# Transformer block: gated convolution mixing, causal attention and gated feed-forward network

A Trainium2 kernel in Tile, and a series of changes to it. Each change is traced through the code, then its result is given.

The kernel normalises 1040 token rows, transposes them into `xnT`, and runs a list of dense items through the class `Dense`, whose `step` advances the open item by one of its 24 steps. Each fp32 operand of a product is split into an F32R high part, mostly made on Activation, and a low part, made on DVE or Pool, and the partial products are summed in PSUM banks. The main loop interleaves two attention generators, `stage1` and `stage2`, with dense steps by a cost account, and later phases project, normalise and run the feed-forward part. Pools are opened and closed as phases change, with `reuse_waits="tile"`, and tile dependencies order the engines. `in_program_order` adds scheduling edges that keep the instructions of each listed engine, DMAs apart, in traced order.

## The inputs

The reference program's inputs, by name, type and shape:

~~~text
x: float32 [1, 1024, 1024]
meta_tokens: float32 [16, 1024]
g_pre_mix: float32 [1, 1024]
w_in: float32 [1, 1024, 8192]
conv_w_mix: float32 [1, 3, 1024]
w_proj_conv: float32 [1, 1024, 1024]
w_proj_attn: float32 [1, 1024, 1024]
b_gate: float32 [1, 2, 1024]
w_out: float32 [1, 1024, 1024]
g_post_mix: float32 [1, 1024]
g_pre_ffn: float32 [1, 1024]
w_up_gate: float32 [1, 1024, 5632]
conv_w_ffn: float32 [1, 3, 2816]
w_down: float32 [1, 2816, 1024]
g_post_ffn: float32 [1, 1024]
~~~

## The kernel

This version passes the check below. Parts that the changes do not touch are left out, as marked.

~~~python
from contextlib import ExitStack
import concourse.bass as bass
import concourse.tile as tile
from concourse import mybir
from concourse.masks import make_identity
from concourse._compat import with_exitstack
F32 = mybir.dt.float32
F32R = mybir.dt.float32r
AF = mybir.ActivationFunctionType
ALU = mybir.AluOpType
PSUM = bass.MemoryType.PSUM
P = 128
D = 1024
KB = D // P
NMETA = 16
T0 = 14
NT = 1040
NQ = NT - T0
CH = NQ // 3
QB = CH // 3
NPAIR = 8
DFF = 2816
NFF = DFF // P
EPS = 1e-6
HALF = [(0, 258), (258, 256)]
NJ = 514
KEYS = [(0, P)] + [(P + QB * i, QB) for i in range(8)]
@with_exitstack
def block_kernel(ctx, tc, x, meta_tokens, g_pre_mix, w_in, channels, w_proj_conv,
# ... lines 30 to 32 left out
    def pool(name, bufs=1, side="left", space=None):
        kw = dict(name=name, bufs=bufs, reuse_waits="tile")
        if space is not None:
            kw["space"] = space
        else:
            kw["side"] = side
        return tc.tile_pool(**kw)
    const = ctx.enter_context(pool("const"))
    wpool = ctx.enter_context(pool("weights", 2, "right"))
    ident = const.tile([P, P], F32, name="ident")
    make_identity(nc, ident)
    par = const.tile([P, 40], F32, name="par")
# ... lines 45 to 51 left out
    h_d = tc.dram_tile([NQ, D], F32, name="h_d")
    def split(hi, lo, src, lo_engine=None):
        nc.scalar.copy(hi, src)
        (lo_engine or nc.vector).tensor_tensor(lo, src, hi.bitcast(F32), op=ALU.subtract)
    def rstd_of(small, ssq, n):
        v = small.tile([P, 1], F32, name="v", tag="v")
        s = small.tile([P, 1], F32, name="s", tag="s")
        t = small.tile([P, 1], F32, name="t", tag="t")
        v, s, t, ssq = v[:n], s[:n], t[:n], ssq[:n]
        nc.vector.tensor_scalar(v, ssq, 1.0 / D, EPS, op0=ALU.mult, op1=ALU.add)
        nc.scalar.activation(s, v, AF.Sqrt)
        nc.vector.reciprocal(s, s)
        nc.vector.scalar_tensor_tensor(t, s, v, s, op0=ALU.mult, op1=ALU.mult)
        nc.vector.tensor_scalar(t, t, -0.5, 1.5, op0=ALU.mult, op1=ALU.add)
        nc.vector.tensor_tensor(s, s, t, op=ALU.mult)
        return s
    class Dense:
        def __init__(self, pspool, items):
            self.ps = pspool
            self.items = items
            self.raw, self.hl = {}, {}
            self.i, self.gen, self.total, self.later = 0, None, 0, []
        def defer(self, n, fn):
            self.later.append((self.total + n, fn))
        def flush(self, limit=None):
            while self.later and (limit is None or self.later[0][0] <= limit):
                self.later.pop(0)[1]()
        def load(self, i):
            if i < len(self.items) and i not in self.raw and i not in self.hl:
                w = self.items[i][0]
                raw = wpool.tile([P, D], F32, name="raw", tag="raw")
                nc.sync.dma_start(raw, w)
                self.raw[i] = raw
        def prep(self, i):
            if i < len(self.items) and i not in self.hl:
                self.load(i)
                raw = self.raw.pop(i)
                hi = wpool.tile([P, D], F32R, name="whi", tag="whi")
                lo = wpool.tile([P, D], F32R, name="wlo", tag="wlo")
                nc.scalar.copy(hi, raw)
                for a in range(0, D, 256):
                    c = slice(a, a + 256)
                    nc.gpsimd.tensor_tensor(lo[:, c], raw[:, c], hi[:, c].bitcast(F32),
                                            op=ALU.subtract)
                self.hl[i] = (hi, lo)
        def run(self, i):
# ... lines 98 to 102 left out
            for ci, (a, n) in enumerate(chunks):
                ps = self.ps.tile([P, 512], F32, name="mm", tag="mm")[:, :n]
# ... lines 105 to 116 left out
        def chunk(self):
            return [self.step() for _ in range(8)][-1]
        def step(self):
            while self.i < len(self.items):
                if self.gen is None:
                    self.gen = self.run(self.i)
                try:
                    next(self.gen)
                    self.total += 1
                    self.flush(self.total)
                    return True
                except StopIteration:
                    self.gen = None
                    self.i += 1
            return False
        def until(self, i):
            while self.i < i and self.step():
                pass
            self.flush()
    def col_block(w, c):
        return w[c]
# ... lines 138 to 144 left out
    xnT = xnt_pool.tile([P, 2, KB, NT], F32R, name="xnT")
    upper = xnt_pool.tile([QB, NT], F32, name="upper")
# ... lines 147 to 149 left out
    def to_features(dst_hi, dst_lo, src, n, pp):
        for j in range(2):
            tp = pp.tile([P, 512], F32, name="tp", tag="tp")
            for k in range(4):
                kb = 4 * j + k
                nc.tensor.transpose(tp[:, k * P:k * P + n], src[:n, kb * P:(kb + 1) * P],
                                    ident[:n, :n])
            tv = tp.rearrange("p (k n) -> p k n", k=4)[:, :, :n]
            split(dst_hi[:, 4 * j:4 * j + 4], dst_lo[:, 4 * j:4 * j + 4], tv)
# ... lines 159 to 161 left out
    def w_mix(k, b):
        return par[:, k * 8 + b:k * 8 + b + 1]
    def bias_gate(k, b):
        return par[:, 24 + k * 8 + b:24 + k * 8 + b + 1]
    def w_ffn(k, b):
        return par_ffn[:, k * NFF + b:k * NFF + b + 1]
    def conv3(dst, src, n, wt):
        nc.scalar.activation(dst, src[:, 2:2 + n], AF.Copy, scale=wt(2))
        nc.vector.scalar_tensor_tensor(dst, src[:, 1:1 + n], wt(1), dst, op0=ALU.mult, op1=ALU.add)
        nc.vector.scalar_tensor_tensor(dst, src[:, 0:n], wt(0), dst, op0=ALU.mult, op1=ALU.add)
    def src_x(kb, a, n):
        return xnT[:, 0, kb, a:a + n], xnT[:, 1, kb, a:a + n]
    CH_Q = [(T0, CH), (T0 + CH, CH), (T0 + 2 * CH, CH)]
    CH_C = [(T0 - 2, CH + 2), (T0 + CH, CH), (T0 + 2 * CH, CH)]
    CH_K = [(0, T0 + CH), (T0 + CH, CH), (T0 + 2 * CH, CH)]
    QH, QL, KK, V = {}, {}, {}, {}
    def item_q(p):
        def evac(ci, a, n, ps):
            if ci == 0:
                QH[p] = [heads.tile([P, NQ], F32R, name="qh", tag="qh") for _ in range(2)]
                QL[p] = [heads.tile([P, NQ], F32R, name="ql", tag="ql") for _ in range(2)]
# ... lines 183 to 193 left out
    def item_k(p):
        def evac(ci, a, n, ps):
            if ci == 0:
                KK[p] = [heads.tile([P, NT], F32R, name="kk", tag="kk") for _ in range(2)]
            c = slice(a, a + n)
            for h in range(2):
                own, other = slice(64 * h, 64 * h + 64), slice(64 - 64 * h, 128 - 64 * h)
                k = KK[p][h]
                nc.scalar.copy(k[own, c], ps[own])
                nc.vector.tensor_tensor(k[other, c], ps[own], k[own, c].bitcast(F32), op=ALU.subtract)
        return (col_block(w_in, 32 + p), src_x, CH_K, evac)
    def item_v(p):
        st = {}
        def evac(ci, a, n, ps):
            if ci == 0:
                st["vt"] = work.tile([P, NT], F32, name="vt", tag="wk", bufs=4)
# ... lines 210 to 213 left out
            vv = heads.tile([P, 9, 2, P], F32R, name="vv", tag="vv", bufs=2)
            V[p] = vv
            def tokens(k0, kn, m):
                tp = ps_tp.tile([P, 512], F32, name="tp", tag="tp")
                for k in range(kn):
                    s0 = KEYS[k0 + k][0]
                    nc.tensor.transpose(tp[:m, k * P:(k + 1) * P], vt[:, s0:s0 + m], ident)
                tv = tp[:m, :kn * P].rearrange("p (k h d) -> p k h d", k=kn, h=2)
                split(vv[:m, k0:k0 + kn, :, 0:64], vv[:m, k0:k0 + kn, :, 64:128], tv)
            dense.defer(1, lambda: tokens(0, 4, P))
            dense.defer(2, lambda: tokens(4, 4, P))
            dense.defer(3, lambda: tokens(8, 1, QB))
        return (col_block(w_in, 40 + p), src_x, CH_K, evac)
    def items_conv(cb):
        st = {}
        def evac_c(ci, a, n, ps):
            if ci == 0:
                st["c"] = work.tile([P, NT], F32, name="cc", tag="wk", bufs=4)
            nc.scalar.copy(st["c"][:, a - 12:a - 12 + n], ps)
        def evac_h(ci, a, n, ps):
            c = st["c"][:, a - 12:a - 12 + n]
            nc.vector.tensor_tensor(c, c, ps, op=ALU.mult)
            if ci == 2:
                st["y"] = work.tile([P, NT], F32, name="yy", tag="wk", bufs=4)
                conv3(st["y"][:, :NQ], st["c"], NQ, lambda k: w_mix(k, cb))
        def evac_b(ci, a, n, ps):
            y = st["y"][:, a - T0:a - T0 + n]
            nc.vector.tensor_tensor(y, y, ps, op=ALU.mult)
            if ci == 2:
                nc.sync.dma_start(y_d[cb * P:(cb + 1) * P, :], st["y"][:, :NQ])
# ... lines 244 to 246 left out
    def item_gate(which, ob):
        st = {}
        def evac(ci, a, n, ps):
            if ci == 0:
                st["g"] = gate_pool().tile([P, NT], F32, name="gt", tag="wk", bufs=gp["n"])
            g = st["g"]
            nc.scalar.activation(g[:, a - T0:a - T0 + n], ps, AF.Sigmoid, bias=bias_gate(which, ob))
            if ci == 2:
                nc.sync.dma_start((gc_d, ga_d)[which][ob * P:(ob + 1) * P, :], g[:, :NQ])
        return (col_block(w_in, 48 + 8 * which + ob), src_x, CH_Q, evac)
    gp = {"p": work, "n": 4}
    def gate_pool():
        return gp["p"]
    COST1, COST2 = (726.0, 1752.0, 2778.0), (1000.0, 1900.0, 2800.0)
    def stage1(p, h, g):
        res = []
        qh, ql, kk = QH[p][h], QL[p][h], KK[p][h]
        for b in range(3 * g, 3 * g + 3):
            nk = P + QB * b
            q0 = QB * b
            fl = work.tile([P, NT], F32, name="fl", tag="fl")[:QB]
            be = work.tile([P, NT], F32, name="be", tag="be", bufs=6)[:QB]
# ... lines 269 to 271 left out
            while c0 < nk:
                n = min(wch, nk - c0)
                z = ps_z.tile([P, 512], F32, name="z", tag="z")[:QB, :n]
# ... lines 275 to 283 left out
            def weights(fl=fl, be=be, nk=nk):
                nc.vector.tensor_tensor_scan(fl[:, :nk][:, ::-1], fl[:, :nk][:, ::-1],
                                             upper[:, NT - nk:][:, ::-1], 1.0,
                                             op0=ALU.mult, op1=ALU.max)
                w = -(-(nk - 1) // (-(-nk // 384)))
                for a in range(0, nk - 1, w):
                    e = min(a + w, nk - 1)
                    nc.gpsimd.tensor_tensor(be[:, a:e], be[:, a:e], fl[:, a + 1:e + 1],
                                            op=ALU.mult)
                nc.gpsimd.affine_select(out=be[:, nk - QB:nk], in_=be[:, nk - QB:nk],
                                        pattern=[[-1, QB]], compare_op=ALU.is_gt, fill=0.0,
                                        base=0, channel_multiplier=1)
# ... lines 296 to 300 left out
    def stage2(p, h, g):
# ... lines 302 to 304 left out
        av = ps_av.tile([P, 512], F32, name="av", tag="av")[:, :CH]
        pend = []
        def products(kb, n, off, ah, al):
            w = vv[:n, kb, h, :]
            nc.tensor.matmul(av[:, off:], w, ah[:n, off:], start=(kb == 0), stop=False)
            nc.tensor.matmul(av[:, off:], w, al[:n, off:], start=False, stop=(kb == nkb - 1))
        unit = COST2[g] / (nkb + 3)
        for kb in range(nkb):
# ... lines 313 to 315 left out
            tp = ps_tp.tile([P, 512], F32, name="tp", tag="tp")
# ... lines 317 to 319 left out
            ah = work.tile([P, CH], F32R, name="ah", tag="ah", bufs=4)
            al = work.tile([P, CH], F32R, name="al", tag="al", bufs=4)
# ... lines 322 to 329 left out
        if (h, g) == (0, 0):
            OT[p] = work.tile([P, NT], F32, name="ot", tag="wk", bufs=4)
# ... lines 332 to 340 left out
    gate_items = [item_gate(1, ob) for ob in range(8)] + [item_gate(0, ob) for ob in range(8)]
    n_gate = [1, 1, 1, 1, 1, 1, 1, 4]
    items, marks = [], []
    items += [item_v(0), item_q(0), item_k(0)]
    gi = 0
    for p in range(NPAIR):
        items += items_conv(p)
        for _ in range(n_gate[p]):
            items.append(gate_items[gi])
            gi += 1
        if p + 1 < NPAIR:
            items += [item_v(p + 1), item_q(p + 1), item_k(p + 1)]
        marks.append(len(items))
    items += gate_items[gi:]
    n_gates = len(items)
    dense = Dense(ps_mm, items)
    def start_items(x_block):
        gens = [dense.run(0), dense.run(1)]
        def chunk(i, n):
            for _ in range(n):
                next(gens[i], None)
        for c in range(3):
            for b in range(3):
                x_block(3 * c + b)
                if c > 0 and b < 2:
                    chunk(b, 8)
        chunk(0, 9)
        chunk(1, 9)
    with ExitStack() as p0:
        small = p0.enter_context(pool("p0s", 2, "right"))
        gb = work.tile([P, NT], F32, name="gb", tag="wk", bufs=4)[:, :D]
        junk = work.tile([P, NT], F32, name="junk", tag="wk", bufs=4)[:, :D]
        warm = small.tile([P, 1], F32, name="warm", tag="v")
        nc.vector.memset(warm, 1.0)
        nc.scalar.activation(warm, warm, AF.Sqrt)
        xts = {}
        def x_load(b):
            n = P if b < 8 else 16
            xt = work.tile([P, NT], F32, name="xt", tag="be", bufs=6)[:, :D]
            if b == 0:
                nc.sync.dma_start(xt[:NMETA, :], meta_tokens)
                nc.sync.dma_start(xt[NMETA:, :], x[:P - NMETA, :])
            elif b < 9:
                nc.sync.dma_start(xt[:n, :], x[P * b - NMETA:P * b - NMETA + n, :])
            xts[b] = xt
        def x_block(b):
            if b + 3 < 9:
                x_load(b + 3)
            n = P if b < 8 else 16
            xt = xts[b]
            xn = work.tile([P, NT], F32, name="xn", tag="fl")[:, :D]
            ssq = small.tile([P, 1], F32, name="ssq", tag="ssq")
            nc.scalar.activation((xn if b < 2 else junk)[:n], xt[:n], AF.Square, accum_out=ssq[:n])
            r = rstd_of(small, ssq, n)
            nc.vector.scalar_tensor_tensor(xn[:n], xt[:n], r, gb[:n], op0=ALU.mult, op1=ALU.mult)
            to_features(xnT[:, 0, :, b * P:b * P + n], xnT[:, 1, :, b * P:b * P + n], xn, n, ps_tp)
        x_load(0)
        nc.sync.dma_start(gb, g_pre_mix.partition_broadcast(P))
        x_load(1)
        x_load(2)
        dense.load(0)
        dense.load(1)
        nc.sync.dma_start(par, channels[:, :40])
        start_items(x_block)
    dense.i, dense.total = 2, 48
    first = len(nc.cur_bb.bb.instructions)
    dense.until(3)
    LAG = 2500.0
    units_in_order = [(p, h, g) for p in range(NPAIR) for h in range(2) for g in range(3)]
    cost1, cost2 = COST1, COST2
    total1, total2 = 16 * sum(cost1), 16 * sum(cost2)
    pair1 = 2 * sum(cost1)
    def stream1():
        for u in units_in_order:
            for c in stage1(*u):
                yield c, u
    def stream2():
        for u in units_in_order:
            for c in stage2(*u):
                yield c, u
    s1, s2 = stream1(), stream2()
    done1, done2, n1, n2 = 0.0, 0.0, 0, 0
    ends1, t = [], 0.0
    for u in units_in_order:
        t += cost1[u[2]]
        ends1.append(t)
    ends2, t = [], 0.0
    for u in units_in_order:
        t += cost2[u[2]]
        ends2.append(t)
    cur, credit = 0, 0.0
    ratio = 1.0 + total2 / total1
    while True:
        pick2 = done2 / total2 <= done1 / total1
        if n2 < len(ends1) and done1 < min(ends1[n2] + LAG, total1):
            pick2 = False
        if n1 >= len(ends1) or n1 >= n2 + 2:
            pick2 = True
        got = next(s2 if pick2 else s1, None)
        if got is None:
            break
        cost = got[0]
        if cur < NPAIR:
            left = max((pair1 * (cur + 1) - done1) * ratio, cost)
            credit += cost * (24 * marks[cur] - dense.total) / left
            while credit >= 1.0 and dense.i < marks[cur]:
                dense.step()
                credit -= 1.0
        else:
            dense.step()
        if pick2:
            done2 += cost
            while n2 < len(ends2) and done2 >= ends2[n2] - 0.5:
                n2 += 1
        else:
            done1 += cost
            while n1 < len(ends1) and done1 >= ends1[n1] - 0.5:
                n1 += 1
            if n1 >= len(ends1):
                late.pop(0)()
            if cur < NPAIR and done1 >= pair1 * (cur + 1) - 0.5:
                dense.until(marks[cur])
                cur, credit = cur + 1, 0.0
    at_ctx.close()
    slots_abc = ctx.enter_context(ExitStack())
    slotA = slots_abc.enter_context(pool("slotA", 1, "right"))
    slotB = slots_abc.enter_context(pool("slotB", 1, "right"))
    slotC = slots_abc.enter_context(pool("slotC", 1, "right"))
    s_ctx = ctx.enter_context(ExitStack())
    sw = s_ctx.enter_context(pool("sw", 2, "right"))
    gp["p"], gp["n"] = sw, 2
    def slot_tile(pl, name):
        return pl.tile([P, 2, KB, CH], F32R, name=name, tag="t")
    def load_split(tiles, src_d, kb):
        raw = sw.tile([P, NT], F32, name="ld", tag="ld")
        nc.sync.dma_start(raw[:, :NQ], src_d[kb * P:(kb + 1) * P, :])
        for c in range(3):
            split(tiles[c][:, 0, kb, :], tiles[c][:, 1, kb, :], raw[:, c * CH:(c + 1) * CH])
    yT = [slot_tile(pl, "yT") for pl in (slotA, slotB, slotC)]
    k = 0
    for _ in range(3 * (n_gates - dense.i)):
        if k < 8:
            load_split(yT, y_d, k)
            k += 1
        dense.chunk()
    while k < 8:
        load_split(yT, y_d, k)
        k += 1
    xnt_ctx.close()
    m_ctx = ctx.enter_context(ExitStack())
    mpool = m_ctx.enter_context(pool("mblk", 2))
    slots_de = ctx.enter_context(ExitStack())
    slotD = slots_de.enter_context(pool("slotD"))
    slotE = slots_de.enter_context(pool("slotE"))
    slotF = slots_de.enter_context(pool("slotF"))
    oT = [slot_tile(pl, "oT") for pl in (slotD, slotE, slotF)]
    CH3 = [(0, CH), (CH, CH), (2 * CH, CH)]
    def src_of(tiles):
        def src(kb, a, n):
            c = a // CH
            t, o = tiles[c], a - c * CH
            return t[:, 0, kb, o:o + n], t[:, 1, kb, o:o + n]
        return src
    def item_pc(ob):
        st = {}
        def evac(ci, a, n, ps):
            if ci == 0:
                st["g"] = sw.tile([P, NT], F32, name="gcl", tag="wk")
                nc.sync.dma_start(st["g"][:, :NQ], gc_d[ob * P:(ob + 1) * P, :])
            g = st["g"]
            nc.vector.tensor_tensor(g[:, a:a + n], g[:, a:a + n], ps, op=ALU.mult)
            if ci == 2:
                nc.sync.dma_start(m_d[ob * P:(ob + 1) * P, :], g[:, :NQ])
        return (col_block(w_proj_conv, ob), src_of(yT), CH3, evac)
    mb = {}
    def m_tile(b):
        mb[b] = mpool.tile([P, 2, KB, QB], F32R, name="mb", tag="mb")
        return mb[b]
    def item_pa(ob):
        st = {}
        def evac(ci, a, n, ps):
            if ci == 0:
                st["g"] = sw.tile([P, NT], F32, name="gal", tag="wk")
                st["m"] = sw.tile([P, NT], F32, name="ml", tag="ld")
                nc.sync.dma_start(st["g"][:, :NQ], ga_d[ob * P:(ob + 1) * P, :])
                nc.sync.dma_start(st["m"][:, :NQ], m_d[ob * P:(ob + 1) * P, :])
            g, m = st["g"][:, a:a + n], st["m"][:, a:a + n]
            nc.vector.tensor_tensor(g, g, ps, op=ALU.mult)
            nc.gpsimd.tensor_tensor(g, g, m, op=ALU.add)
            if ci == 0:
                for b in range(2):
                    t = mb.get(b)
                    if t is None:
                        t = m_tile(b)
                    split(t[:, 0, ob, :], t[:, 1, ob, :], g[:, b * QB:(b + 1) * QB])
            if ci == 2:
                gv = st["g"][:, 2 * QB:NQ].rearrange("p (b n) -> p b n", n=QB)
                nc.sync.dma_start(mm_d[:, :, ob * QB:(ob + 1) * QB].rearrange("b p n -> p b n"), gv)
        return (col_block(w_proj_attn, ob), src_of(oT), CH3, evac)
    items += [item_pc(ob) for ob in range(8)] + [item_pa(ob) for ob in range(8)]
    k = 0
    for _ in range(24):
        dense.chunk()
        if k < 8:
            load_split(oT, o_d, k)
            k += 1
    w_o = [slot_tile(pl, "w_o") for pl in (slotA, slotB, slotC)]
    wo_raw = {}
    def load_wo(i):
        wo_raw[i] = wpool.tile([P, D], F32, name="raw", tag="raw")
        nc.sync.dma_start(wo_raw[i], w_out[i])
    def split_wo(i):
        rv = wo_raw.pop(i).rearrange("p (k n) -> p k n", k=KB)
        for c in range(3):
            a, e = max(i * P, c * CH), min((i + 1) * P, (c + 1) * CH, D)
            if a < e:
                o = slice(a - c * CH, e - c * CH)
                split(w_o[c][:, 0, :, o], w_o[c][:, 1, :, o], rv[:, :, a - i * P:e - i * P], nc.gpsimd)
    for i in range(24):
        if i % 3 == 0:
            load_wo(i // 3)
        dense.chunk()
        if i % 3 == 1:
            split_wo(i // 3)
    s_ctx.close()
    slots_de.close()
    psA.close()
    psB = ctx.enter_context(ExitStack())
    ps_mm2 = psB.enter_context(pool("ps_mm2", 3, space=PSUM))
    ps_tp2 = psB.enter_context(pool("ps_tp2", 2, space=PSUM))
    ps_o = psB.enter_context(pool("ps_o", 3, space=PSUM))
    x_ctx = ctx.enter_context(ExitStack())
    xr_pools = [x_ctx.enter_context(pool(f"xr{c}")) for c in range(2)]
    xr = [pl.tile([P, KB, 2 * n], F32, name="xr", tag="t") for pl, (_, n) in zip(xr_pools, HALF)]
    nc.gpsimd.memset(xr[1][:, :, NQ - 2 * HALF[0][1]:], 0.0)
    early = x_ctx.enter_context(pool("early"))
    ops = {name: early.tile([P, 2, 4, NJ], F32R, name=f"op{name}") for name in ("B11", "T1")}
    par_ffn = early.tile([P, 66], F32, name="par_ffn")
    nc.sync.dma_start(par_ffn, channels[:, 40:])
    o_ctx = ctx.enter_context(ExitStack())
    osml = o_ctx.enter_context(pool("osml", 4))
    ow = o_ctx.enter_context(pool("ow"))
    xvs = [pl.tile([P, D], F32, name=f"xv{i}") for i, pl in enumerate((early, ow))]
    rws = [pl.tile([P, D], F32, name=f"row{i}") for i, pl in enumerate((early, ow))]
    tmp0 = ow.tile([P, 512], F32, name="tmp0")
    g_pre2 = ow.tile([P, D], F32, name="g_pre2")
    g_post = ow.tile([P, D], F32, name="g_post")
# ... lines 588 to 590 left out
    def load_m(b):
        if b in mb or b > 8:
            return
        raw = mpool.tile([P, D], F32, name="mraw", tag="mraw")[:, :KB * QB]
        raw = raw.rearrange("p (k n) -> p k n", k=KB)
        nc.sync.dma_start(raw, mm_d[b - 2].rearrange("p (k n) -> p k n", k=KB))
        t = m_tile(b)
        split(t[:, 0], t[:, 1], raw, nc.gpsimd if b > 5 else nc.vector)
    def out_products(b, c):
        n = min(CH, D - c * CH)
        ps = ps_o.tile([P, 512], F32, name="po", tag="po")[:QB, :n]
        m = mb[b]
        for kb in range(KB):
            mh, ml = m[:, 0, kb, :], m[:, 1, kb, :]
            wh, wl = w_o[c][:, 0, kb, :n], w_o[c][:, 1, kb, :n]
            nc.tensor.matmul(ps, mh, wh, start=(kb == 0), stop=False)
            nc.tensor.matmul(ps, ml, wh, start=False, stop=False)
            nc.tensor.matmul(ps, mh, wl, start=False, stop=(kb == KB - 1))
        return ps
    def out_evac(b, c, ps, ssq):
        cs = slice(c * CH, min(c * CH + CH, D))
        nc.scalar.activation(rows[b][:QB, cs], ps, AF.Square, accum_out=ssq[:QB, c:c + 1])
        nc.vector.tensor_tensor(rows[b][:QB, cs], ps, g_post[:QB, cs], op=ALU.mult)
    def load_x(b):
        t, xv = b * QB, xvs[b % 2][:QB]
        if b == 0:
            nc.scalar.dma_start(xv[0:2], meta_tokens[T0:NMETA, :])
            nc.scalar.dma_start(xv[2:], x[0:QB - 2, :])
        else:
            nc.scalar.dma_start(xv, x[t - 2:t - 2 + QB, :])
    def post_block(b, ssq, between=(lambda: None, lambda: None)):
# ... lines 622 to 624 left out
        s0 = osml.tile([P, 1], F32, name="s0", tag="s0")
# ... lines 626 to 630 left out
        s2 = osml.tile([P, 1], F32, name="s2", tag="s2")
# ... lines 632 to 635 left out
        def transposed():
            for j in range(2):
                tp = ps_tp2.tile([P, 512], F32, name="tp", tag="tp")
# ... lines 639 to 654 left out
    def quarter(r, which):
        a, e = r
        c = 0 if e <= HALF[0][1] else 1
        a, e = a - HALF[c][0], e - HALF[c][0]
        v = xr[c].rearrange("p k (j two) -> p k j two", two=2)[:, :, a:e]
        return {"E1": v[:, 0:4, :, 0], "O1": v[:, 0:4, :, 1],
                "E2": v[:, 4:8, :, 0], "O2": v[:, 4:8, :, 1]}[which]
    def op_split(name, r, which, engine):
        t = ops[name][:, :, :, r[0]:r[1]]
        split(t[:, 0], t[:, 1], quarter(r, which), engine)
    def sub(engine, out, a, b):
        engine.tensor_tensor(out, a, b, op=ALU.subtract)
    def x_t1(r):
        sub(nc.vector, quarter(r, "O1"), quarter(r, "O1"), quarter(r, "E1"))
    def x_t2(r):
        sub(nc.vector, quarter(r, "O1"), quarter(r, "O2"), quarter(r, "O1"))
    def x_t3(r):
        sub(nc.vector, quarter(r, "E1"), quarter(r, "O1"), quarter(r, "E1"))
    def x_t4(r):
        sub(nc.vector, quarter(r, "E2"), quarter(r, "E2"), quarter(r, "O1"))
    R0 = HALF[0]
    R1, R2 = (258, 399), (399, NJ)
    RL = (258, NJ)
    ring_at, ring_pool = [0], {}
    RING = ["wlo", "whi", "wlo", "whi", "mraw", "mraw", "ap", "ap"]
    def ring_tile():
        tag = RING[ring_at[0] % len(RING)]
        ring_at[0] += 1
        pl = {"wlo": wpool, "whi": wpool, "mraw": mpool}.get(tag) or ring_pool["ap"]
        return pl.tile([P, 2, 512], F32R, name="a_op", tag=tag)
    pairs = [(base + 2 * p, base + 2 * p + 1) for p in range(NFF // 2) for base in (0, NFF)]
    raws, a_ops = {}, {}
    def load_pair(i):
        if i < len(pairs):
            raws[i] = []
            for o in pairs[i]:
                raw = wpool.tile([P, D], F32, name="raw", tag="raw")
                nc.sync.dma_start(raw, w_up_gate[o])
                raws[i].append(raw)
    def prep_pair(i):
# ... lines 695 to 701 left out
        else:
            tmp_s = shared.get("tmp")
            if tmp_s is None:
                tmp_s = shared["tmp"] = mpool.tile([P, 512], F32, name="tmp_s", tag="mb")
        def keep(name, src):
            t = ring_tile()
            split(t[:, 0], t[:, 1], src, nc.gpsimd)
            got[name] = t
# ... lines 710 to 728 left out
    def products(i, j0, n, bank, evac):
        a_of = a_ops[i]
        def mm(ps, a, b, start, stop):
            wt, xt = a_of[a], ops[b]
            for kb in range(4):
                k = slice(kb * P, (kb + 1) * P)
                xh, xl = xt[:, 0, kb, j0:j0 + n], xt[:, 1, kb, j0:j0 + n]
                nc.tensor.matmul(ps, wt[:, 0, k], xh, start=start and kb == 0, stop=False,
                                 skip_group_check=True)
                nc.tensor.matmul(ps, wt[:, 0, k], xl, start=False, stop=False,
                                 skip_group_check=True)
                nc.tensor.matmul(ps, wt[:, 1, k], xh, start=False, stop=stop and kb == 3,
                                 skip_group_check=True)
# ... lines 742 to 761 left out
        mm(b1, "A22", "T4", False, True)
        evac(1, 0, b1, None)
        yield
    shared = {}
    def snap():
        if "s" not in shared:
            t = mpool.tile([P, 3, 512], F32, name="snap", tag="mb")
            shared["s"] = [t[:, k] for k in range(3)]
        return shared["s"]
    def work():
        if "u" not in shared:
            t = xr_pools[0].tile([P, KB, 2 * HALF[0][1]], F32, name="owork", tag="t")
            t = t.rearrange("p k n -> p (k n)")
            shared["u"] = [t[:, 0:NQ], t[:, NQ:2 * NQ]]
            shared["cv"] = [t[:, 2 * NQ:2 * NQ + D], t[:, 2 * NQ + D:2 * NQ + 2 * D]]
        return shared
    def evac_u(j0, n):
        m = min(n, NQ // 2 - j0)
        def evac(o, par, ps, s):
            u = work()["u"][o].rearrange("p (j two) -> p j two", two=2)[:, j0:j0 + m, par]
            if s is None:
                nc.scalar.copy(u, ps[:, :m])
            else:
                nc.vector.tensor_tensor(u, ps[:, :m], s[:, :m], op=ALU.add)
        return evac
    def evac_g(p):
        left = {0: 2, 1: 2}
        def evac(o, par, ps, s):
            cv = shared["cv"][o]
            v = cv.rearrange("p (j two) -> p j two", two=2)[:, :, par]
            if s is None:
                nc.vector.tensor_tensor(v, v, ps, op=ALU.mult)
            else:
                nc.vector.tensor_tensor(s, ps, s, op=ALU.add)
                nc.gpsimd.tensor_tensor(v, v, s, op=ALU.mult)
            left[o] -= 1
            if not left[o]:
                fb = 2 * p + o
                nc.sync.dma_start(act_d[fb * P:(fb + 1) * P, :], cv)
# ... lines 801 to 827 left out
    for b in range(9):
        load_m(b + 1)
        rows[b] = rws[b % 2]
        sums = osml.tile([P, 3], F32, name="sums", tag="sums")
        for c in range(3):
            ps = out_products(b, c)
            if (b, c) == (8, 2):
# ... lines 835 to 838 left out
                for name in ("T3", "B21", "T2"):
                    ops[name] = late.tile([P, 2, 4, NJ], F32R, name=f"op{name}")
# ... lines 841 to 855 left out
    def bank_of(pl, tag):
        return lambda: pl.tile([P, 512], F32, name="st", tag=tag)
    for k, _ in enumerate(products(0, *HALF[0], bank_of(ps_mm2, "mm"), evac_u(*HALF[0]))):
        if k == 0:
            next(prep0)
        elif k == 1:
# ... lines 862 to 864 left out
            for name in ("T4", "B22"):
                ops[name] = late2.tile([P, 2, 4, NJ], F32R, name=f"op{name}")
# ... lines 867 to 886 left out
    for k, _ in enumerate(products(0, *HALF[1], bank_of(ps_o, "po"), evac_u(*HALF[1]))):
        if k % 2:
            next(prep, None)
    psB.close()
    psC = ctx.enter_context(ExitStack())
    ps_st = psC.enter_context(pool("ps_st", 8, space=PSUM))
    bank = bank_of(ps_st, "st")
    def conv_gelu(p):
        for o in range(2):
            cv = shared["cv"][o]
            conv3(cv, shared["u"][o], D, lambda k: w_ffn(k, 2 * p + o))
            nc.scalar.activation(cv, cv, AF.Gelu_apprx_tanh)
    down_raw, down_ops = {}, {}
    def load_down(kind, fb, tile):
        nc.sync.dma_start(tile, (act_d if kind == "a" else w_down)[fb * P:(fb + 1) * P, :])
        down_raw[kind, fb] = tile
    def split_down(kind, fb, alloc, engine):
        hi, lo = alloc(), alloc()
        split(hi, lo, down_raw.pop((kind, fb)), engine)
        down_ops[kind, fb] = (hi, lo)
    def ring_flat():
        return ring_tile().rearrange("p a n -> p (a n)")
    FIRST = [(kind, fb) for fb in range(2) for kind in ("a", "w")]
    def prep_down_first():
        t = xr_pools[1].tile([P, KB, 2 * HALF[1][1]], F32, name="araw0", tag="t")
        t = t.rearrange("p k n -> p (k n)")
        for k in range(2):
            load_down("a", k, t[:, k * D:(k + 1) * D])
            load_down("w", k, wpool.tile([P, D], F32, name="raw", tag="raw"))
        yield
        for kind, fb in FIRST:
            split_down(kind, fb, ring_flat, nc.gpsimd)
            yield
    last_pair = len(pairs) - 1
    for i in range(1, len(pairs)):
        p, gate = divmod(i, 2)
        if gate:
            conv_gelu(p)
            sets = [products(i, 1, 512, bank, evac_g(p))]
        else:
            sets = [products(i, j0, n, bank, evac_u(j0, n)) for j0, n in HALF]
        for _ in prep:
            pass
        prep = prep_pair(i + 1) if i < last_pair else prep_down_first()
        for si, st in enumerate(sets):
            for k, _ in enumerate(st):
                if gate or (7 * si + k) % 2:
                    next(prep, None)
    late_ctx.close()
    x_ctx.close()
    dw = ctx.enter_context(pool("down"))
    fsml = ctx.enter_context(pool("fsml", 4))
    accs = [dw.tile([P, D], F32, name=f"acc{i}") for i in range(8)]
    def down_tile():
        return dw.tile([P, D], F32R, name="dt", tag="dt", bufs=16)
    g_post2 = dw.tile([P, D], F32, name="g_post2")
    hbs, ssqs = [], {}
    def load_h(tb):
        if tb < 8:
            hb = dw.tile([P, D], F32, name="hb", tag="hb", bufs=3)
            nc.sync.dma_start(hb, h_d[2 + tb * P:2 + (tb + 1) * P, :])
            hbs.append(hb)
    groups = [[2 * g, 2 * g + 1] for g in range(9)] + [[18, 19, 20, 21]]
    def prep_down(fbs, alloc=down_tile):
        todo = [(kind, fb) for fb in fbs for kind in ("a", "w")]
        ahead = 0
        def load_next():
            kind, fb = todo[ahead]
            if kind == "a":
                tile = dw.tile([P, D], F32, name="araw", tag="araw", bufs=2)
            else:
                tile = wpool.tile([P, D], F32, name="raw", tag="raw")
            load_down(kind, fb, tile)
        for k, (kind, fb) in enumerate(todo):
            while ahead < min(len(todo), k + 4):
                load_next()
                ahead += 1
            if k == 0:
                yield
            split_down(kind, fb, alloc, nc.gpsimd)
            yield
    def prep_last(gi):
        yield from prep_down(groups[gi + 1])
        yield from prep_down(groups[-1][2:], ring_flat)
    for gi, fbs in enumerate(groups):
        last = gi == len(groups) - 1
        for _ in prep:
            pass
        if last:
            prep = iter(())
        elif gi == len(groups) - 3:
            prep = prep_last(gi)
        else:
            prep = prep_down(groups[gi + 1][:2])
        if gi == len(groups) - 2:
            nc.sync.dma_start(g_post2, g_post_ffn.partition_broadcast(P))
        if last:
            for tb in range(2):
                load_h(tb)
        for tb in range(8):
            if last:
                ssqs[tb] = fsml.tile([P, 2], F32, name="fs", tag="fs")
                load_h(tb + 2)
            for hf in range(2):
                ps = bank()
                c = slice(hf * 512, (hf + 1) * 512)
                for j, fb in enumerate(fbs):
                    (ah, al), (wh, wl) = down_ops["a", fb], down_ops["w", fb]
                    th, tl = ah[:, tb * P:(tb + 1) * P], al[:, tb * P:(tb + 1) * P]
                    nc.tensor.matmul(ps, th, wh[:, c], start=(j == 0), stop=False)
                    nc.tensor.matmul(ps, tl, wh[:, c], start=False, stop=False)
                    nc.tensor.matmul(ps, th, wl[:, c], start=False, stop=(j == len(fbs) - 1))
                a = accs[tb][:, c]
                if gi == 0:
                    nc.vector.tensor_copy(a, ps)
                else:
                    nc.vector.tensor_tensor(a, a, ps, op=ALU.add)
                if last:
                    sq = dw.tile([P, 512], F32, name="sq", tag="sq", bufs=2)
                    nc.scalar.activation(sq, a, AF.Square, accum_out=ssqs[tb][:, hf:hf + 1])
                    eng = nc.vector if (tb == 7 and hf) else nc.gpsimd
                    eng.tensor_tensor(a, a, g_post2[:, c], op=ALU.mult)
            next(prep, None)
            if last:
                a, hb, s0 = accs[tb], hbs[tb], ssqs[tb]
                nc.vector.tensor_tensor(s0[:, 0:1], s0[:, 0:1], s0[:, 1:2], op=ALU.add)
                r = rstd_of(fsml, s0[:, 0:1], P)
                for hf in range(2):
                    c = slice(hf * 512, (hf + 1) * 512)
                    nc.vector.scalar_tensor_tensor(a[:, c], a[:, c], r, hb[:, c],
                                                   op0=ALU.mult, op1=ALU.add)
                    (nc.sync if hf else nc.scalar).dma_start(out[tb * P:(tb + 1) * P, c], a[:, c])
    in_program_order(tc, nc, first)
def in_program_order(tc, nc, first, engines=("PE",)):
    last = {}
    for ins in list(nc.cur_bb.bb.instructions)[first:]:
        name = ins.engine.name
        if name not in engines or "DMA" in type(ins).__name__.upper():
            continue
        if name in last:
            tc.add_manual_dep(ins, last[name].name,
                              mybir.DependencyInfo(mybir.DependencyClass.NoSync,
                                                   mybir.DependencyReason.DATA),
                              reason="program order")
        last[name] = ins
_OUTS = [((1024, 1024), "float32")]
def _blocks(w):
    import numpy as np
    k, n = w.shape
    return np.ascontiguousarray(
        w.reshape(k // P, P, n // P, P).transpose(2, 1, 0, 3).reshape(n // P, P, k))
def _layout(inputs):
    import numpy as np
    a = {name: np.asarray(v) for name, v in inputs.items()}
    a = {name: v if name == "meta_tokens" else v[0] for name, v in a.items()}
    rows = [a[name].reshape(-1, P) for name in ("conv_w_mix", "b_gate", "conv_w_ffn")]
    return {
        "x": a["x"],
        "meta_tokens": a["meta_tokens"],
        "g_pre_mix": a["g_pre_mix"],
        "w_in": _blocks(a["w_in"]),
        "channels": np.concatenate(rows, axis=0).T,
        "w_proj_conv": _blocks(a["w_proj_conv"]),
        "w_proj_attn": _blocks(a["w_proj_attn"]),
        "w_out": _blocks(a["w_out"]),
        "g_post_mix": a["g_post_mix"],
        "g_pre_ffn": a["g_pre_ffn"],
        "w_up_gate": _blocks(a["w_up_gate"]),
        "w_down": a["w_down"],
        "g_post_ffn": a["g_post_ffn"],
    }
def kernel(**inputs):
    import numpy as _np
    import concourse.bacc as _bacc
    import concourse.tile as _tile
    from concourse import mybir as _mybir
    from concourse.bass_utils import run_bass_kernel_spmd as _run
    nc = _bacc.Bacc("TRN2", target_bir_lowering=False, num_devices=1)
    arrays, args = {}, []
    for name, a in _layout(inputs).items():
        a = _np.ascontiguousarray(a)
        arrays[f"in_{name}_dram"] = a
        args.append(nc.dram_tensor(f"in_{name}_dram", a.shape, _mybir.dt.from_np(a.dtype), kind="ExternalInput").ap())
    for i, (shape, dtype) in enumerate(_OUTS):
        dt = _mybir.dt.from_np(_np.dtype(dtype))
        args.append(nc.dram_tensor(f"out_{i}_dram", shape, dt, kind="ExternalOutput").ap())
    with _tile.TileContext(nc) as tc:
        block_kernel(tc, *args)
    r = _run(nc, [arrays], core_ids=[0])
    return _np.asarray(r.results[0]["out_0_dram"]).reshape(1, 1024, 1024)
~~~

## The check

Each version is built for the chip and then run in the instruction-level simulator with its race detector on. The run must end, and the outputs must be finite and agree with the reference within bounds. A version can fail by a data race (a PSUM bank conflict among them), a semaphore race, a deadlock, NaN or inf, wrong values, a read of memory that it has not written, or a refusal by the build. The simulator fills memory that was never written with NaN and refuses most reads of bytes that still belong to an earlier tile. Tile gives a tile its slot at its first write; tiles of one tag take their slots in the order in which the code first writes them, while other ready work may be reordered; a deadlock over slots is found when the kernel is built.

## Change 1, to the kernel above

~~~diff
--- before.py
+++ after.py
@@ -1017,7 +1017,7 @@
                                                    op0=ALU.mult, op1=ALU.add)
                     (nc.sync if hf else nc.scalar).dma_start(out[tb * P:(tb + 1) * P, c], a[:, c])
     in_program_order(tc, nc, first)
-def in_program_order(tc, nc, first, engines=("PE",)):
+def in_program_order(tc, nc, first, engines=("Pool",)):
     last = {}
     for ins in list(nc.cur_bb.bb.instructions)[first:]:
         name = ins.engine.name
~~~

The helper `in_program_order` now chains the Pool instructions from `first` on in traced order, and no longer those of PE. Two things are to be checked: whether tile dependencies alone keep the matmuls into `mm`, `av` and `st` in accumulation order and their slots obtainable, and whether no chained `nc.gpsimd` instruction waits for a slot that only a later one frees.

An `mm`, `av` or `st` tile is `[P, 512]` F32, 2048 bytes per partition: one whole bank by the Trainium skill's page on PSUM. A group writes only its own tile. Every range `av[:, off:]` ends at the last column, so any two overlap, and the write dependency keeps them in traced order behind the `start=(kb == 0)` matmul. A `start` clears bits of its own bank only, so order between tiles is free. The same page bars GpSimd from PSUM: banks are emptied on Activation and DVE, which no chain holds.

In `prep`, `lo` waits for a `wlo` slot that products on PE free. `be` has six slots, three per unit; `n1 >= n2 + 2` turns to stage 2 before a third unit starts, and Pool's own writes to a `be` tile belong to its unit's `weights`. After `at_ctx.close()` the open gate's `gt` is written by Activation and `yT` by Activation and DVE, `split`'s default. Pool touches neither, so its chain adds no edge between them.

Verdict: it passes the check.

Result: the version passed the check.

## Change 2, on top of change 1

~~~diff
--- before.py
+++ after.py
@@ -461,6 +461,8 @@
             if cur < NPAIR and done1 >= pair1 * (cur + 1) - 0.5:
                 dense.until(marks[cur])
                 cur, credit = cur + 1, 0.0
+    if dense.gen is not None:
+        dense.until(dense.i + 1)
     at_ctx.close()
     slots_abc = ctx.enter_context(ExitStack())
     slotA = slots_abc.enter_context(pool("slotA", 1, "right"))
@@ -1017,7 +1019,7 @@
                                                    op0=ALU.mult, op1=ALU.add)
                     (nc.sync if hf else nc.scalar).dma_start(out[tb * P:(tb + 1) * P, c], a[:, c])
     in_program_order(tc, nc, first)
-def in_program_order(tc, nc, first, engines=("Pool",)):
+def in_program_order(tc, nc, first, engines=("PE", "Activation", "DVE", "Pool")):
     last = {}
     for ins in list(nc.cur_bb.bb.instructions)[first:]:
         name = ins.engine.name
~~~

The change chains PE, Activation, DVE and Pool from `first` on, and steps an open dense item onward before `at_ctx.close()`. Two things are to be checked: whether `dense.until(dense.i + 1)` leaves no item holding a `gt` tile of `work`, and whether each first write under `be`, `fl`, `tp`, `whi` and `wlo` follows, in traced order, the accesses that free its slot.

`step` raises `self.i` only when `next(self.gen)` is exhausted, and starts the following item in the same call. `dense.until(dense.i + 1)` therefore traces the open gate item to its end, sigmoids and store included, plus one step of the next. An item has 24 steps, eight per chunk, and chunk 0's `evac` needs all eight products, so that next item has not called `gate_pool()`. It does so after `gp["p"], gp["n"] = sw, 2`. No `gt` of `work` is accessed behind a `yT` copy.

`be` has six slots and a unit fills three; `n1 >= n2 + 2` puts stage 2 of unit n2 before stage 1 of unit n2 + 2. `fl` is consumed by the multiplies in its own unit's `weights`. In `tokens`, `split` empties `tp` right after its transposes. From `first` on items run singly: of two `whi` and two `wlo` slots, one of each serves the running item and the other, left by a finished one, the next. These waits point back in traced order, as the chains do.

Verdict: it passes the check.

Result: the version passed the check.

## Change 3, on top of change 1

~~~diff
--- before.py
+++ after.py
@@ -1017,7 +1017,7 @@
                                                    op0=ALU.mult, op1=ALU.add)
                     (nc.sync if hf else nc.scalar).dma_start(out[tb * P:(tb + 1) * P, c], a[:, c])
     in_program_order(tc, nc, first)
-def in_program_order(tc, nc, first, engines=("Pool",)):
+def in_program_order(tc, nc, first, engines=("PE", "Activation", "DVE", "Pool")):
     last = {}
     for ins in list(nc.cur_bb.bb.instructions)[first:]:
         name = ins.engine.name
~~~

The change widens the program-order chain from Pool alone to PE, Activation, DVE and Pool, still starting at `first`. Two things are to be checked: whether every access to a `gt` tile of `work` is traced before the `yT` writes that follow `at_ctx.close()`, and whether `stage1` and `stage2` trace each reuse of `be`, `fl` and `tp` after the accesses that free the slot.

`step` raises `self.i` only on exhaustion and enters the next item in the same call, so `dense.until(marks[cur])` at `cur == 7` leaves a gate item open after one step. Stage 2 still owes its last two units, since at `n2` = 46 stage 1 is picked up to `total1`. Those units' six and nine key blocks, charged by `COST2[g] / (nkb + 3)`, bring one `dense.step()` per charge. Chunk 0, eight of 24 steps, ends and writes `gt` in `work`, and chunk 1 ends too; the last two steps of chunk 2 remain.

After `at_ctx.close()`, `load_split(yT, y_d, k)` is traced before `dense.chunk()`. Its `nc.scalar.copy` into `yT` waits for `gt` to be released; `gt` waits for its sigmoid at `ci` 2, chained behind that copy on Activation. The circle is closed. Later `mm` tiles find no bank, as the held ones await sigmoids, and both `raw` slots await `nc.scalar.copy(hi, raw)` in the same chain.

At the second place `be` has six slots, three per unit, and `n1 >= n2 + 2` bounds it; the circle does not pass there.

Verdict: it deadlocks.

Result: the version deadlocked.

~~~text
DeadlockException: Deadlock detected!
Tile raw_11201 (needed by I-11202, InstDMACopy from kernel.py::83) is waiting for a slot of tag 'raw' (without tag= or offset=, a tile's tag is its name) of pool 'weights' (bufs=2); all of that tag's slots are held by raw_10823, raw_11088.
Tile mm_11159 (needed by I-11160, InstMatmult from kernel.py::109) is waiting for a slot of tag 'mm' (without tag= or offset=, a tile's tag is its name) of pool 'ps_mm' (bufs=3); all of that tag's slots are held by mm_11005, mm_11090, mm_11125.
If the tiles on a line above must be live at the same time, raise bufs= for their tag or give some of them another tag.
  line 1073, in kernel: with _tile.TileContext(nc) as tc:
~~~
